# A change to a kernel

A Trainium2 kernel in raw Bass. Each change is traced through the code before it is run; then its result is given, and at the end why.

## The inputs

From the reference program:

~~~python
D_MODEL = 1024
BATCH = 1
SEQ = 512
DEPTH = 2
GRID_W = 64
CTX_LEN = 256
HEAD_DIM = 64
ATTN_DIM = D_MODEL // 2
N_Q_HEADS = ATTN_DIM // HEAD_DIM
N_KV_HEADS = N_Q_HEADS // 4
Q_PER_KV = N_Q_HEADS // N_KV_HEADS
KV_DIM = N_KV_HEADS * HEAD_DIM
GMLP_DIM = D_MODEL - ATTN_DIM
GMLP_GROUP_DIM = 128
N_GMLP_GROUPS = GMLP_DIM // GMLP_GROUP_DIM
CHUNK = 128
MIX_DIM = ATTN_DIM + GMLP_DIM
IN_DIM = ATTN_DIM + 2 * KV_DIM + 2 * GMLP_DIM
FF_DIM = 4 * D_MODEL
Q_BLOCK = 128
ROPE_THETA = 10000.0
EPS = 1e-6
N_MOD = 6
D_MIX = 1024
MLA_HEADS = 6
MLA_Q_RANK = 256
MLA_KV_RANK = 128
MLA_NOPE = 64
MLA_ROPE = 32
MLA_V = 64
POOL_WINDOWS = (2, 4, 8, 16)
POOL_GROUP = 64
POOL_WIDTH = POOL_GROUP * len(POOL_WINDOWS)
FOX_HEADS = 6
FOX_HEAD_DIM = 64
FOX_GATE_BIAS_INIT = 2.0
BLOCK_Q = 128
D_FF = 2816
IN_Q_A = MLA_Q_RANK
IN_KV_A = MLA_KV_RANK
IN_K_ROPE = MLA_ROPE
IN_POOL = POOL_WIDTH
IN_FOX_QKV = 3 * FOX_HEADS * FOX_HEAD_DIM
IN_FOX_F = FOX_HEADS
_drawn_inputs = setup_inputs
def setup_inputs(seed=0):
    out = dict(first_inputs(seed))
    for name, value in second_inputs(seed + 1).items():
        if name != "x":
            out[name + "_2"] = value
    return out
def setup_inputs(seed=0):
    import zlib
    import numpy as np
    out = dict(_drawn_inputs(seed))
    spreads = {}
    factors = {'ctx': 3.222,
     'norm1_g': 4.04,
     'q_norm_g': 8.0,
     'k_norm_g': 8.0,
     'gmlp_norm_g': 6.942,
     'b_spatial': 7.113,
     'norm2_g': 2.79,
     'ffn1_norm_2': 8.0,
     'mix_norm_2': 7.382,
     'q_a_norm_2': 8.0,
     'kv_a_norm_2': 21.626,
     'pool_scale_2': 8.0,
     'ffn2_norm_2': 8.0,
     'final_norm_2': 7.877}
    for name, (base, spread) in spreads.items():
        noise = np.random.default_rng([zlib.crc32(name.encode()), seed]).standard_normal(out[name].shape)
        drawn = base * np.exp(spread * noise) if base else spread * noise
        out[name] = __import__('jax').numpy.asarray(drawn.astype(out[name].dtype))
    for name, factor in factors.items():
        out[name] = (out[name] * factor).astype(out[name].dtype)
    return out
~~~

## The kernel

This version passes the check below. Parts that the changes do not touch are left out, as marked.

~~~python
import math
import numpy as np
import concourse.bass as bass
from concourse import mybir
F32 = mybir.dt.float32
F32R = mybir.dt.float32r
ALU = mybir.AluOpType
ACT = mybir.ActivationFunctionType
AX = mybir.AxisListType
P = 128
D = 1024
KD = D // P
T = 512
C = 256
TT = T // P
CT = C // P
EPS = 1e-6
L = 2
# ... lines 19 to 79 left out
def build_program(nc, a, out):
    from contextlib import ExitStack
    ctx = ExitStack()
    with ctx:
        slab = ctx.enter_context(nc.sbuf_tensor("slab", [P, 53120], F32))
        at = [nc.sbuf_base - 53120 * 4]
# ... lines 86 to 150 left out
        ps = ctx.enter_context(nc.psum_tensor("ps", [P, 8 * BANK], F32))
        ident = konst[:, K_IDENT:K_IDENT + P]
        def bank(b, n=BANK):
            return ps[:, b * BANK:b * BANK + n]
# ... lines 155 to 163 left out
        W = {"lat": T, "ctx": C}
        names = ("w_hi w_lo chunk_done z_taken gate_taken up_taken silu_ready relu_ready t_ready mid_hi mid_lo r_taken "
                 "sq_done sq_part sq_last rs_col rs_diag rs_cast sumsq sum_ready root_ready rstd_ready norm_t h_hi h_lo "
                 "warm_zero mod_used mod_taken mod_turned mod_added fd_free macc msum madd ws_turned ws_copied g_turned g_var g_root g_rs g_hat g_mixed gm_s gm_t gm_hi gm_lo "
                 "k_ms k_root k_rs k_n q_ms q_sum q_root q_rs q_rot q_fin k_his k_los q_his q_los v_turned v_copied "
# ... lines 169 to 173 left out
        dma_names = ("w_loaded0 w_loaded1 mod_loaded0 mod_loaded1 mod_loaded2 mod_loaded3 fd_loaded0 fd_loaded1 fd_loaded2 "
                     "ctx_loaded konst_loaded rows_loaded "
                     "x_loaded rope_loaded ws_loaded rf_loaded mla_loaded bd_loaded stored").split()
        S = {n: ctx.enter_context(nc.semaphore(n)) for n in names + dma_names}
# ... lines 178 to 182 left out
        for n in ("z_taken", "r_taken", "t_ready", "relu_ready", "mid_lo"):
# ... lines 184 to 196 left out
            def at(self, name, k):
                return self.base[name] + k
# ... lines 199 to 201 left out
            counts = dict(rs_col=1, rs_diag=sum(W[s] // P for s in sets), rs_cast=len(sets)) if compact else dict(rstd_ready=n)
            Stage("norm", dict(counts, sum_ready=1, root_ready=n, norm_t=KD * len(sets), h_hi=KD * len(sets),
                               h_lo=KD * len(sets)), sets=sets, a_col=a_col, b_col=b_col, to_h=to_h, block2=block2, compact=compact)
        def col(r):
            return lambda s, m: pc[:, r + m:r + m + 1]
        def no_shift(s, m):
            return zero_col[:, 0:1]
        Stage("setup", {})
        Stage("mod", {})
        for l in range(L):
            both = ("lat", "ctx")
            more = both if l < L - 1 else ("lat",)
            def a_col(i, l=l):
                return lambda s, m: gains[:, l, i, 0 if s == "lat" else 1, m:m + 1]
            def b_col(i, l=l):
                return lambda s, m: modv[:, l, 24 * i + m, (0 if s == "lat" else 1):(1 if s == "lat" else 2)]
            def gate(i, l=l):
# ... lines 219 to 225 stand in the diff
            for s in more[::-1]:
                nq = W[s] // P
                keys = C + T if s == "lat" else C
                U = 8 * nq
                groups = U * (2 if keys > BANK else 1)
                n_prep = 6 if s == "lat" else 8
                Stage("attention", dict(s_ready=U, s_max=U, p_exp=U, p_inv=U, p_norm=U, p_turned=groups, q_his=n_prep, q_los=n_prep,
                                        pt_act=groups // 2, pt_dve=groups // 2, pv_done=U // 2,
                                        ao_hi=4, ao_lo=4, gm_hi=4 * len(more) * (s == "lat"), gm_lo=4 * len(more) * (s == "lat")),
                      first=True, s=s, l=l, nq=nq, heads=8, qk=heads_qk, ahead=ahead, leads=s != "lat", last_keys=s == more[-1],
                      gm=[(s2, g) for s2 in more for g in range(4)] if s == "lat" else [])
                ahead = stages[-1]
            Stage("linear_r", dict(r_taken=8, sumsq=1, sq_part=1, sq_last=len(more)), 8, src="w_out", l=l, sets=more, gate=gate(0), group=None,
                  final=True, kt=KD, prep=None, block2=False)
            add_norm(more, a_col(1), b_col(1))
            for g in range(FF1_GROUPS):
                Stage("linear_sqrelu", dict(relu_ready=8, t_ready=8, mid_hi=8, mid_lo=8), 8, l=l, sets=more, group=g)
                last = g == FF1_GROUPS - 1
                ends = last and l == L - 1
                split_sq = len(more) * (last and not ends)
                Stage("linear_r", dict(r_taken=8, sumsq=1 * last, norm_t=8 * ends, h_hi=8 * ends, h_lo=8 * ends,
                                       sq_part=int(split_sq > 0), sq_last=split_sq), 8,
                      src="w_ff2", l=l, sets=more, gate=gate(1), group=g, final=last, kt=KD,
                      prep=(R_F1, hh_lat, hl_lat) if ends else None, block2=ends)
        lat = ("lat",)
        for l in range(L):
# ... lines 252 to 255 left out
            for part in ("ffn1", "mix", "ffn2"):
                if part == "mix":
                    Stage("linear_z2", dict(z_taken=16, sum_ready=1, root_ready=1, rstd_ready=1), 16, l=l, sets=lat)
# ... lines 259 to 264 left out
                    U = 12 * TT
                    Stage("attention", dict(s_ready=U, s_max=U, p_exp=U, p_inv=U, p_norm=U, p_turned=U, q_his=20, q_los=20, sel_done=6, o_zero=4, c_rows=4, c_lo=4, pt_act=U,
                                            pv_done=U // 2, ao_hi=6, ao_lo=6),
                          first=False, s="lat", l=l, nq=TT, heads=12, mixer=mixer, z2=z2, ahead=None, leads=False)
# ... lines 269 to 288 left out
        Stage("finish", dict(sum_ready=1, root_ready=1, rs_col=1, y_turned=1, y_copied=TT, y_scaled=TT))
# ... lines 290 to 317 left out
        for st in stages:
# ... lines 319 to 327 left out
        def feeds(st):
            return id(st) in feed_ends
# ... lines 330 to 362 left out
        k_rs = {"lat": scr[:, 5888:6400], "ctx": scr[:, 6400:6656]}
        def squares(t, s):
            if t == 2:
                return zt(4, s)
            if t == 3:
                return scr[:, 7424:7936] if s == "lat" else zt(5, s)
            if s == "lat":
                return scr[:, 9472:9984] if t == 1 else scr[:, 8960:9472]
            return scr[:, 256:512] if t == 1 else scr[:, 0:256]
        def z1_taken(t):
            return Z1_TILES.index(t) + 1
        def among_units(st, u):
            if not (st.first and st.last_keys):
                return None
            return ({1: "sums", 2: "biases", 3: "k0", 4: "hi", 5: "k1", 6: "rotate", 7: "turn", 8: "lo"} if st.l == 0 else
                    {1: "turn", 4: "k0", 6: "k1", 7: "hi", 9: "lo"}).get(u)
        def g_bank(g, s):
# ... lines 380 to 388 stand in the diff
        def q_scale(st, u):
            hd, qt = unit(st, u)
            t = qt + (TT if st.s == "ctx" else 0)
            return rq[:, t, hd:hd + 1]
        k_all = scr[:, 5120:5888]
        v_all = scr[:, 6656:7424].rearrange("p (t f) -> p t f", t=6)
        wq_b = scr[:, 0:1536].rearrange("p (k h m) -> p k h m", k=2, h=MLA_H)
        wkv_b = scr[:, 11392:12160].rearrange("p (a h f) -> p a h f", a=2, h=MLA_H)
        mla_kt = [scr[:, 1920 + 512 * i:2432 + 512 * i] for i in range(6)]
        mla_qt = [scr[:, 4992 + 512 * i:5504 + 512 * i] for i in range(6)]
        mla_sq = [scr[:, 8064 + 512 * i:8576 + 512 * i] for i in range(3)]
        mla_rs = [scr[:, 9600 + 512 * i:10112 + 512 * i] for i in range(2)]
        mla_tb = z[:, 10240:10752]
        pool_bd = scr[:, 11136:11392].rearrange("p (j m) -> p j m", j=2)
        ctx_hi, ctx_lo = ctx_scr[:, 0:2048], ctx_scr[:, 2048:4096]
        pool_a = ctx_lo[:, 0:1024].rearrange("p (j t) -> p j t", j=2)
        pool_b = ctx_lo[:, 1024:2048].rearrange("p (j t) -> p j t", j=2)
# ... lines 406 to 413 left out
        def att_pt(st, u, c0, c1):
            p0 = (8960 + 768 * (u % 4)) if st.first else 9088 + 512 * (u % 4)
            return scr[:, p0 + c0:p0 + c1]
# ... lines 417 to 465 left out
            return found
        def on_act(st, i):
            return i % 2 == 0 if st.first else True
        def copies(st, i, act):
            return sum(on_act(st, j) == act for j in range(i))
        def units_of(st):
            return st.heads * st.nq
        def steps(st, more):
            return range(units_of(st) + (0 if st.leads else more))
        def older(st, u, back):
            if u >= back:
                return (st, u - back) if u - back < units_of(st) else (None, 0)
            before = st.ahead
            if before and u - back + units_of(before) >= 0:
                return before, u - back + units_of(before)
            return None, 0
        def lag(st):
# ... lines 483 to 494 stand in the diff
            if r not in at:
                return None
            hd = 2 * pair + 2 + at.index(r)
            if st.first:
                if hd < st.heads:
                    return st.s, hd
                return ("lat", hd - st.heads) if st.s == "ctx" else None
            return hd if hd < st.heads else None
        def low_behind(st):
            return 2 if st.nq > 2 else 1
        def q_rows(s, hd):
            r = 64 * (hd % 2)
            q = q_hl[hd % 4]
            return zt(hd // 2, s)[r:r + 64, :], q[r:r + 64, 0:W[s]], q[64 - r:128 - r, 0:W[s]]
        def scr_tile(a0):
            return scr_r[:, a0:a0 + T]
        def split2(hd):
# ... lines 512 to 541 left out
        S_WIDE = 32
# ... lines 543 to 547 left out
        def next_split(u):
            if u < 0:
                return None
            c = 16 if u == S_WIDE - 1 else chunk_ends(u) and chunk_ends(u) + 1
# ... lines 552 to 577 left out
        with nc.Block() as block:
            @block.sync
            def _(sp):
# ... lines 581 to 613 left out
                for st in stages:
                    if st.kind == "setup":
# ... lines 616 to 619 left out
                        for t in range(TT):
                            sp.dma_start(z[:, t * D:(t + 1) * D], a["x"][0, t * P:(t + 1) * P, :]).then_inc(S["x_loaded"], 16)
                        mod_load(0)
                        for t in range(CT):
                            sp.dma_start(z[:, (TT + t) * D:(TT + t + 1) * D], a["ctx"][0, t * P:(t + 1) * P, :]
# ... lines 625 to 632 left out
                    elif st.kind == "linear_z":
# ... lines 634 to 637 left out
                        for c in range(2 if st.l == 0 else 0, st.chunks):
                            load_chunk(st, c, c % 2, KD, w[:, :, Z1_TILES[c] * P:(Z1_TILES[c] + 1) * P])
                            if c == 3:
                                if st.chunk0:
                                    sp.wait_ge(S["chunk_done"], st.chunk0)
                                sp.dma_start(ws_raw[:, :, :], a["w_spatial"][st.l].rearrange("g p q -> p g q")
                                             ).then_inc(S["ws_loaded"], 16)
                                for g in range(4):
                                    sp.dma_start(ws_bias[:, g, :], a["b_spatial"][st.l, g:g + 1, :].to_broadcast([P, P])
                                                 ).then_inc(S["ws_loaded"], 16)
                            if feeds(st):
                                load_pieces(st, c - 2)
                    elif st.kind == "linear_z2":
# ... lines 651 to 654 left out
                        for c in range(16):
# ... lines 656 to 679 left out
                            else:
                                t = Z2_TILES[c]
                                c0 = 128 * t if t < 3 else 416 + 128 * (t - 3)
                                load_chunk(st, c, c % 2, KD, w[:, :, c0:c0 + P])
                    elif st.kind == "linear_r":
# ... lines 685 to 687 left out
                        if feeds(st):
# ... lines 689 to 691 left out
                    elif st.kind == "linear_sqrelu":
                        w = rows_of(a["w_ff1"][st.l], 0, KD)
                        if feeds(st):
# ... lines 695 to 703 left out
                    elif st.kind == "finish":
                        for t in range(TT):
# ... lines 706 to 709 left out
                        sp.wait_ge(S["stored"], 16 * TT)
            @block.tensor
            def _(pe):
# ... lines 713 to 804 left out
                def column_sums(n, b):
                    pe.wait_ge(S["macc"], n + 1)
                    l, blk = feed_blocks[n]
                    for m in range(4):
                        for c in range(conds_of(l, blk)):
                            mm = nc.tensor.matmul(bank(b)[:, 2 * m + c:2 * m + c + 1], feed_acc(n, c)[:, m * P:(m + 1) * P],
                                                  one_col[:], start=True, stop=True)
                    mm.then_inc(S["msum"], 1)
# ... lines 813 to 821 left out
                def sums_of(st, banks, name):
                    if feeds(st):
                        pe.wait_ge(S[name], st.at(name, 7))
                        for n, b in zip(feed_ends[id(st)], banks):
                            if turned_sums(n):
                                turn_sums(st, n, name)
                            else:
                                column_sums(n, b)
# ... lines 830 to 836 left out
                def beside_units(st, u):
                    z2, mx = st.z2, st.mixer
                    c, part = chunk_of(u), u % PART
                    if c < len(Z2_TILES):
                        if part == 0:
                            pe.wait_ge(S["w_lo"], z2.chunk0 + c + 1)
                            pe.wait_ge(S["z_taken"], z2.at("z_taken", max(c, Z2_AHEAD - 1) if c > Z2_AHEAD else Z2_AHEAD - 1))
# ... lines 844 to 847 left out
                    if u == 1:
                        pe.wait_ge(S["z_taken"], z2.at("z_taken", Z2_AHEAD))
# ... lines 850 to 869 left out
                    if u in (19, 22, 25):
# ... lines 871 to 875 left out
                        for t in range(TT):
                            mm = nc.tensor.transpose(bank(1)[:, t * P:(t + 1) * P], zt(11 + j)[:, t * P:(t + 1) * P], ident)
                        mm.then_inc(S["fox_vt"], 1)
                    if u == S_WIDE - 2:
# ... lines 880 to 883 left out
                def rotate(i):
                    nc.tensor.matmul(bank(7), konst[:, K_ROT64:K_ROT64 + P], zt(i), start=True, stop=True
                                     ).then_inc(S["q_rot"], 1)
# ... lines 887 to 898 left out
                for st in stages:
                    if st.kind == "setup":
# ... lines 901 to 904 left out
                        def turn_x(i0, i1):
                            for i in range(i0, i1):
# ... lines 907 to 913 left out
                        pe.wait_ge(S["x_loaded"], 16 * TT)
                        turn_x(0, 2 * TT)
# ... lines 916 to 919 left out
                    elif st.kind == "mod":
# ... lines 921 to 938 left out
                        turn_x(2 * TT, 2 * (TT + CT))
                        block(1)
                        pe.wait_ge(S["x_copied"], 2 * (TT + CT))
# ... lines 942 to 954 left out
                    elif st.kind == "norm":
# ... lines 956 to 962 left out
                        if not feeds(linear[[x.chunk0 for x in linear].index(st.chunk0) - 1]):
# ... lines 964 to 977 left out
                    elif st.kind == "linear_z":
                        def free(c, s):
                            pe.wait_ge(S["z_taken"], c + (st.at("z_taken", 0) + s - 1))
                        def chunk(c, name):
                            hi, lo = h[name]
                            def before(k):
                                n = KD * (name == "ctx") + k + 1
                                pe.wait_ge(S["h_lo"], st.at("h_lo", n - 2 * KD))
                            return products(bank(up_banks[name] + c % 2, W[name]), c % 2, KD, hi, lo, W[name],
                                            before if c == 0 else None)
                        def g_turn(j):
                            for i, s, t in g_tiles(j, st.more):
                                mm = nc.tensor.transpose(g_bank(i, s)[:, t * P:(t + 1) * P], zt(10 + i, s)[:, t * P:(t + 1) * P], ident)
                            mm.then_inc(S["g_turned"], 1)
                        def g_mix(j):
                            pe.wait_ge(S["g_hat"], st.at("g_hat", j + 1))
                            for i, s, t in g_tiles(j, st.more):
# ... lines 995 to 1005 stand in the diff
                        for c in range(2):
                            pe.wait_ge(S["w_lo"], st.chunk0 + c + 1)
                            free(c, 0)
                        product_pair([bank(c, T) for c in range(2)], KD, hh_lat, hl_lat, T,
                                     lambda k: pe.wait_ge(S["h_lo"], st.at("h_lo", k + 1 - 2 * KD)))
                        for c, name in [(0, "ctx"), (1, "ctx")] + [(c, s) for c in range(2, 14) for s in st.more]:
                            if name == "lat":
                                pe.wait_ge(S["w_lo"], st.chunk0 + c + 1)
                                free(c, 0)
                            mm = chunk(c, name)
                            if name != (st.sets if c < 2 else st.more)[-1]:
                                continue
                            mm.then_inc(S["chunk_done"], 1)
                            if c == 2:
                                pe.wait_ge(S["z_taken"], st.at("z_taken", 2))
                                for s, b in (("lat", 2), ("ctx", 3)):
                                    mm = nc.tensor.matmul(bank(b, W[s]), konst[:, K_AVG64:K_AVG64 + P], squares(4, s),
                                                          start=True, stop=True)
                                mm.then_inc(S["k_ms"], 1)
                                for s, b in (("lat", 6), ("ctx", 7)):
                                    for t in range(W[s] // P):
                                        mm = nc.tensor.transpose(bank(b)[:, t * P:(t + 1) * P], zt(5, s)[:, t * P:(t + 1) * P], ident)
                                mm.then_inc(S["v_turned"], 1)
                            if c == 4:
                                pe.wait_ge(S["k_root"], st.at("k_root", 1))
                                pe.wait_ge(S["v_copied"], st.at("v_copied", 1))
                                pe.wait_ge(S["ws_loaded"], st.at("ws_loaded", 80))
                                for g in range(4):
                                    mm = nc.tensor.transpose(bank(2)[:, g * P:(g + 1) * P], ws_raw[:, g, :], ident)
                                mm.then_inc(S["ws_turned"], 1)
                                if feeds(st):
                                    column_sums(0, 7)
                            if c == 5:
                                pe.wait_ge(S["ws_copied"], st.at("ws_copied", 1))
                                g_turn(0)
                            if c == 6:
                                if feeds(st):
# ... lines 1043 to 1072 stand in the diff
                                pe.wait_ge(S["q_fin"], st.at("q_fin", 3))
                                rotate(2)
                        if not feeds(st):
                            pe.wait_ge(S["q_fin"], st.at("q_fin", 4))
                            rotate(3)
                    elif st.kind == "linear_z2":
                        mx = st.mixer
                        def h_ready(k):
                            pe.wait_ge(S["h_lo"], st.at("h_lo", k + 1 - KD))
                        for c in range(Z2_AHEAD):
                            pe.wait_ge(S["w_lo"], st.chunk0 + c + 1)
                            pe.wait_ge(S["z_taken"], st.at("z_taken", c - 1))
                            products(bank(c % 2), c % 2, KD, hh_lat, hl_lat, T, h_ready if c == 0 else None
                                     ).then_inc(S["chunk_done"], 1)
                            if c == 0:
                                norm_sum(st, {"lat": 4})
                            if c == 2:
# ... lines 1090 to 1129 left out
                    elif st.kind == "linear_r":
# ... lines 1131 to 1158 left out
                        elif tail(st):
                            run_linear(st, taken, down_banks, mid2, inputs="mid_lo", splits=[(0, 2, st.sets)])
                            for c in (2, 4, 6):
                                run_linear(st, taken, down_banks, mid2, splits=[(c, c + 2, st.sets)])
                                if c == 4:
                                    turn_y(st, range(4), range(TT))
# ... lines 1165 to 1171 left out
                        else:
                            run_linear(st, taken, down_banks, mid1 if st.src == "w_ff2" else mid2, inputs="mid_lo")
                        sums_of(st, (2, 6), "r_taken")
                    elif st.kind == "attention":
                        if st.first:
                            pe.wait_ge(S["z_taken"], st.at("z_taken", -1))
                            pe.wait_ge(S["gm_s"], st.at("gm_s", 0))
                            pe.wait_ge(S["v_copied"], st.at("v_copied", 0))
                        else:
                            pe.wait_ge(S["r_const"], 4)
                            pe.wait_ge(S["mla_vc"], st.mixer.at("mla_vc", 4))
                        U = st.heads * st.nq
                        def scores(u):
                            hd, qt = unit(st, u)
                            n = n_keys(st, qt)
                            if st.at("p_exp", u + 1 - s_depth(st, u)) > 0:
                                pe.wait_ge(S["p_exp"], st.at("p_exp", u + 1 - s_depth(st, u)))
# ... lines 1189 to 1195 stand in the diff
                                    pe.wait_ge(S["q_los"], st.at("q_los", hd - 1))
                                    pe.wait_ge(S["k_los"], st.qk.at("k_los", 2 + 2 * (hd // 4)))
                                q = q_hl[hd % 4][:, qt * P:(qt + 1) * P]
                                for c0 in range(0, n, BANK):
                                    c1 = min(n, c0 + BANK)
                                    nc.tensor.matmul(dst[:, c0:c1], q, k_hi[:, hd // 4, c0:c1], start=True, stop=False)
                                    mm = nc.tensor.matmul(dst[:, c0:c1], q, k_lo[hd // 4][:, c0:c1], start=False, stop=True)
                            else:
                                if qt == 0:
                                    pe.wait_ge(S["q_los"], st.at("q_los", 2 * hd - 2))
                                    if hd >= MLA_H:
                                        f = hd - MLA_H
                                        pe.wait_ge(S["sel_done"], st.at("sel_done", f + 1))
                                        if f < 4:
                                            pe.wait_ge(S["c_rows"], st.at("c_rows", f + 1))
                                            pe.wait_ge(S["c_lo"], st.at("c_lo", f + 1))
                                r1 = MLA_D if hd < MLA_H else P
# ... lines 1213 to 1234 left out
                        def values(st, v):
# ... lines 1236 to 1243 left out
                            if st.first and pair == 1 and qt == 0:
                                pe.wait_ge(S["q_fin"], st.qk.at("q_fin", 5))
# ... lines 1246 to 1253 left out
                            for kt in range(nk):
                                for r in range(2):
# ... lines 1256 to 1259 left out
                                    else:
                                        c0 = kt * P + 64 * r
                                        val = zt(11 + (hd - MLA_H) // 2)[:, c0:c0 + 64]
# ... lines 1263 to 1266 left out
                        for u in steps(st, lag(st) + 2):
                            if u < U:
                                scores(u)
                                if among_units(st, u) == "sums":
                                    pe.wait_ge(S["q_fin"], st.qk.at("q_fin", 4))
                                    column_sums(3, 7)
# ... lines 1273 to 1283 left out
                    elif st.kind == "finish":
                        pe.wait_ge(S["sumsq"], st.at("sumsq", 0))
                        for t in range(TT):
# ... lines 1287 to 1292 left out
            def _(act):
# ... lines 1294 to 1319 left out
                def prepare(qk, s, hd):
                    if s == "lat":
                        act.wait_ge(S["q_fin"], qk.at("q_fin", 2 + hd // 2))
                    else:
                        act.wait_ge(S["z_taken"], qk.at("z_taken", z1_taken(hd // 2)))
# ... lines 1325 to 1339 left out
                def beside_units(st, u):
# ... lines 1341 to 1356 left out
                    if u == S_WIDE:
# ... lines 1358 to 1363 left out
                def prepare2(st, hd):
# ... lines 1365 to 1373 left out
                    else:
                        act.wait_ge(S["z_taken"], st.z2.at("z_taken", 12 + 2 * ((hd - MLA_H) // 2) - 1))
# ... lines 1376 to 1387 left out
                for st in stages:
                    if st.kind == "setup":
# ... lines 1390 to 1413 left out
                        def take_x(i0, i1):
                            for i in range(i0, i1):
                                act.wait_ge(S["x_turned"], i + 1)
                                t, k0 = i // 2, 4 * (i % 2)
                                dst = x_lat[:, k0:k0 + 4, t * P:(t + 1) * P] if t < TT else \
                                    x_ctx[:, k0:k0 + 4, (t - TT) * P:(t - TT + 1) * P]
# ... lines 1420 to 1423 left out
                        take_x(0, 2 * TT)
# ... lines 1425 to 1441 left out
                        act.wait_ge(S["x_copied"], 2 * TT)
                        square_x("lat", 0)
                        take_x(2 * TT, 2 * (TT + CT))
                        act.wait_ge(S["x_copied"], 2 * (TT + CT))
# ... lines 1446 to 1463 left out
                    elif st.kind == "linear_z2":
                        deferred_root(st)
                        mx = st.mixer
                        for c in range(Z2_AHEAD):
                            if c == 1:
                                act.wait_ge(S["rf_loaded"], mx.at("rf_loaded", 48))
                            if 1 <= c <= 3:
                                act.wait_ge(S["z_taken"], st.at("z_taken", c))
# ... lines 1472 to 1494 left out
                    elif st.kind == "linear_z":
                        up_banks = {"lat": 0, "ctx": 4}
                        def hat(j):
                            act.wait_ge(S["g_rs"], st.at("g_rs", j + 1))
                            for n, (g, s, t) in enumerate(g_tiles(j, st.more)):
                                o = nc.scalar.activation(zt(10 + g, s)[:, t * P:(t + 1) * P], g_bank(g, s)[:, t * P:(t + 1) * P],
                                                         ACT.Identity, bias=gmu[:, n, :], scale=grs[:, n, :])
                            o.then_inc(S["g_hat"], 1)
                        def g_root(j):
                            n = len(g_tiles(j, st.more))
                            act.wait_ge(S["g_var"], st.at("g_var", j + 1))
                            nc.scalar.activation(grs[:, 0:n, :], grs[:, 0:n, :], ACT.Sqrt).then_inc(S["g_root"], 1)
                        for c in range(st.chunks):
                            if c < 13:
                                split(st.chunk0 + c + 2, c % 2, KD if c < 12 else next_kt(st))
                            if c == 3:
                                act.wait_ge(S["k_ms"], st.at("k_ms", 1))
                                root(k_rs["lat"], bank(2))
                                root(k_rs["ctx"], bank(3, C)).then_inc(S["k_root"], 1)
                                act.wait_ge(S["v_turned"], st.at("v_turned", 1))
                                nc.scalar.activation(v_all[:, 2:6, :].rearrange("p t f -> p (t f)"), bank(6), ACT.Copy)
                                nc.scalar.activation(v_all[:, 0:2, :].rearrange("p t f -> p (t f)"), bank(7, C), ACT.Copy
                                                     ).then_inc(S["v_copied"], 1)
# ... lines 1518 to 1524 stand in the diff
                            sets = st.sets if c < 2 else st.more
                            for name in sets:
                                b = bank(up_banks[name] + c % 2, W[name])
                                if t < 4:
                                    o = nc.scalar.activation(zt(t, name), b, ACT.Identity, scale=pc[:, R_QK + st.l:R_QK + st.l + 1])
                                else:
                                    o = nc.scalar.activation(zt(t, name), b, ACT.Gelu_apprx_tanh if t >= 6 else ACT.Copy)
                            if t <= 4:
                                if t == 2:
                                    act.wait_ge(S["q_fin"], st.at("q_fin", 1))
                                for name in sets:
                                    o = nc.scalar.activation(squares(t, name), bank(up_banks[name] + c % 2, W[name]), ACT.Square)
                            o.then_inc(S["z_taken"], 1)
                            if c == 4:
                                act.wait_ge(S["ws_turned"], st.at("ws_turned", 1))
                                nc.scalar.activation(ws_t.rearrange("p g q -> p (g q)"), bank(2), ACT.Copy
# ... lines 1541 to 1543 left out
                            if c in (8, 9):
                                kv = c - 8
                                act.wait_ge(S["q_fin"], st.at("q_fin", 1))
# ... lines 1547 to 1549 left out
                            if c == 12:
                                if feeds(st):
                                    act.wait_ge(S["fd_free"], 16)
                                for hd in range(2):
                                    prepare(st, "ctx" if "ctx" in st.more else "lat", hd)
# ... lines 1555 to 1613 left out
                    elif st.kind == "attention":
# ... lines 1615 to 1626 left out
                        for u in steps(st, lag(st) + 3):
# ... lines 1628 to 1645 left out
                            if st.first and u >= 3 and u % 2 and u // 2 <= len(st.gm):
                                s2, g = st.gm[u // 2 - 1]
                                act.wait_ge(S["gm_t"], st.qk.at("gm_t", g + 1))
# ... lines 1649 to 1658 left out
                        if not st.leads:
                            take_out(st, st.heads // 2 - 1)
                    elif st.kind == "finish":
                        use_table(ACT.Sqrt)
                        act.wait_ge(S["sum_ready"], st.at("sum_ready", 1))
                        root(rs_col[:, 0:TT], bank(y_bank(3, 1))[:, Y_SUMS:Y_SUMS + TT]).then_inc(S["root_ready"], 1)
                        act.wait_ge(S["rs_col"], st.at("rs_col", 1))
                        act.wait_ge(S["y_turned"], st.at("y_turned", 0))
                        for t in range(TT):
# ... lines 1668 to 1670 left out
            def _(dve):
# ... lines 1672 to 1763 left out
                def take_z2(z2, c):
                    dve.wait_ge(S["chunk_done"], z2.chunk0 + c + 1)
                    t = Z2_TILES[c]
                    if 5 <= t < 8:
                        nc.vector.scalar_tensor_tensor(zt(t), bank(c % 2 if c < Z2_AHEAD else 0), HD ** -0.5, rstd2, ALU.mult,
                                                       ALU.mult).then_inc(S["z_taken"], 1)
                    else:
                        nc.vector.tensor_tensor(zt(t), bank(c % 2 if c < Z2_AHEAD else 0), rstd2, ALU.mult
                                                ).then_inc(S["z_taken"], 1)
                def ahead_of_unit(st, u):
                    c = chunk_ends(u)
                    if c is not None:
                        take_z2(st.z2, c)
                        if c == len(Z2_TILES) - 1:
                            nc.vector.memset(marks[:, 0:1], 0.0).then_inc(S["z_taken"], 1)
                def beside_units(st, u):
# ... lines 1780 to 1794 left out
                    if u == S_WIDE + 2:
# ... lines 1796 to 1801 left out
                def turn(qk, i, n, dst):
                    dve.wait_ge(S["q_rot"], qk.at("q_rot", n + 1))
                    if n:
                        dve.wait_ge(S["q_fin"], qk.at("q_fin", n))
# ... lines 1806 to 1808 left out
                    nc.vector.tensor_tensor(dst, zt(i), tmp, ALU.add).then_inc(S["q_fin"], 1)
# ... lines 1810 to 1815 left out
                for st in stages:
# ... lines 1817 to 1901 left out
                    elif st.kind == "linear_z":
                        add_biases()
                        def g_stats(j, first, last):
                            tiles = g_tiles(j, st.more)
# ... lines 1906 to 1915 left out
                        def g_rstd(j):
                            n = len(g_tiles(j, st.more))
                            dve.wait_ge(S["g_root"], st.at("g_root", j + 1))
                            link(nc.vector.reciprocal(grs[:, 0:n, :], grs[:, 0:n, :]))
                            nc.vector.scalar_tensor_tensor(gmu[:, 0:n, :], mv[:, 0:n, 0:1], -1.0, grs[:, 0:n, :], ALU.mult, ALU.mult
                                                           ).then_inc(S["g_rs"], 1)
                        def scaled(j):
                            dve.wait_ge(S["g_mixed"], st.at("g_mixed", j + 1))
                            for g in (2 * j, 2 * j + 1):
                                for s in st.more:
                                    nt = W[s] // P
                                    o = nc.vector.scalar_tensor_tensor(
                                        zt(10 + g, s).rearrange("p (t c) -> p t c", t=nt),
                                        g_bank(g, s).rearrange("p (t c) -> p t c", t=nt),
                                        pc[:, R_GM + 4 * st.l + g:R_GM + 4 * st.l + g + 1],
                                        ws_bias[:, g:g + 1, :].to_broadcast([P, nt, P]), ALU.mult, ALU.add)
                            o.then_inc(S["gm_s"], 1)
                        def modulation_done(n, b):
# ... lines 1934 to 1939 stand in the diff
                            if c < 13:
                                split(st.chunk0 + c + 2, c % 2, KD if c < 12 else next_kt(st))
                            if c == 4:
                                dve.wait_ge(S["k_root"], st.at("k_root", 1))
                                nc.vector.reciprocal(k_rs["lat"], k_rs["lat"])
                                nc.vector.reciprocal(k_rs["ctx"], k_rs["ctx"]).then_inc(S["k_rs"], 1)
                                dve.wait_ge(S["k_rs"], st.at("k_rs", 1))
                                gk = pc[:, R_QK + 2 + st.l:R_QK + 3 + st.l]
                                nc.vector.scalar_tensor_tensor(zt(4), zt(4), gk, k_rs["lat"], ALU.mult, ALU.mult
                                                               ).then_inc(S["k_n"], 1)
                                nc.vector.scalar_tensor_tensor(k_part("ctx"), zt(4, "ctx"), gk, k_rs["ctx"], ALU.mult, ALU.mult
                                                               ).then_inc(S["k_n"], 1)
                                modulation_done(0, 7)
                            if c == 5:
                                dve.wait_ge(S["rope_loaded"], 16)
                                dve.wait_ge(S["g_turned"], st.at("g_turned", 1))
                                g_stats(0, 0, half)
                            if c == 6:
                                g_stats(0, half, 2 * half)
                                turn(st, 4, 0, k_part("lat"))
# ... lines 1960 to 1978 stand in the diff
                                dve.wait_ge(S["q_root"], st.at("q_root", 1))
                                x = q_scales(st.more, 0, 4)
                                nc.vector.reciprocal(x, x).then_inc(S["q_rs"], 1)
                            if c == 12:
                                scaled(1)
                                turn(st, 2, 3, zt(2))
                                for hd in range(2):
                                    prepare(st.at("q_his", hd + 1), "ctx" if "ctx" in st.more else "lat", hd)
                    elif st.kind == "linear_z2":
                        deferred_rstd(st)
                        mx = st.mixer
                        u2 = z[:, 3 * T:5 * T].rearrange("p (j t) -> p j t", j=2)
                        ft = zt(15)[0:FOX_H, :]
                        def normed(k, r, rs):
                            nc.vector.scalar_tensor_tensor(zt(k), zt(k), pc[:, r:r + 1], rs, ALU.mult, ALU.mult
                                                           ).then_inc(S["mla_n"], 1)
                        for c in range(Z2_AHEAD):
# ... lines 1996 to 2004 left out
                            if c == 7:
                                dve.wait_ge(S["z_taken"], st.at("z_taken", 4))
# ... lines 2007 to 2033 left out
                    elif st.kind == "linear_r":
                        add_biases()
                        def pair(c, nkt):
                            for s in range(2):
                                if feeds(st):
# ... lines 2039 to 2066 left out
                        if feeds(st):
# ... lines 2068 to 2072 left out
                    elif st.kind == "linear_sqrelu":
                        add_biases()
                        def pair(c, nkt):
                            for s in range(2):
                                if feeds(st):
# ... lines 2078 to 2090 left out
                        if feeds(st):
# ... lines 2092 to 2117 left out
                    elif st.kind == "attention":
# ... lines 2119 to 2131 left out
                        for u in steps(st, lag(st) + 3):
                            if not st.first:
                                ahead_of_unit(st, u)
                            if u < U:
# ... lines 2136 to 2139 left out
                                if st.first:
                                    if u == 0:
                                        dve.wait_ge(S["q_rs"], st.at("q_rs", 0))
# ... lines 2143 to 2179 left out
                        if not st.leads:
                            lower_out(st, st.heads // 2 - 1)
                    elif st.kind == "finish":
                        dve.wait_ge(S["root_ready"], st.at("root_ready", 1))
                        nc.vector.reciprocal(rs_col[:, 0:TT], rs_col[:, 0:TT]).then_inc(S["rs_col"], 1)
                        dve.wait_ge(S["rs_col"], st.at("rs_col", 1))
                        for t in range(TT):
                            dve.wait_ge(S["y_turned"], st.at("y_turned", int(t == TT - 1)))
# ... lines 2188 to 2190 left out
            def _(pool):
# ... lines 2192 to 2207 left out
                nc.gpsimd.memset(marks[:, 3:4], 0.0).then_inc(S["z_taken"], 2)
# ... lines 2209 to 2212 left out
                for st in stages:
# ... lines 2214 to 2224 left out
                    elif st.kind == "linear_z":
                        for g in range(4):
                            pool.wait_ge(S["gm_s"], st.at("gm_s", 1 + g // 2))
                            pool.wait_ge(S["z_taken"], st.at("z_taken", z1_taken(6 + g)))
                            for s in st.more:
                                o = nc.gpsimd.tensor_tensor(zt(6 + g, s), zt(10 + g, s), zt(6 + g, s), ALU.mult)
                            o.then_inc(S["gm_t"], 1)
# ... lines 2232 to 2249 left out
                    elif st.kind == "linear_z2":
# ... lines 2251 to 2256 left out
                        pool.wait_ge(S["z_taken"], st.at("z_taken", 6))
# ... lines 2258 to 2285 left out
~~~

## The check

Each version is built for the chip and then run in the instruction-level simulator with its race detector on. The run must end, and the outputs must be finite and agree with the reference within bounds. A version can fail by a data race, a semaphore race, a deadlock, NaN or inf, wrong values, a read of memory that it has not written, or a refusal by the build. The simulator fills memory that was never written with NaN and refuses most reads of bytes that still belong to an earlier tile.

## Change 1, to the kernel above

~~~diff
--- before.py
+++ after.py
@@ -219,7 +219,7 @@
                 return lambda s, m: modv[:, l, bass.ds(24 * i + 16 + m, 1), 0 if s == "lat" else 1]
             add_norm(both, a_col(0), b_col(0))
             Stage("linear_z", dict(z_taken=14, ws_turned=1, ws_copied=1, g_turned=2, g_var=2, g_root=2, g_rs=2, g_hat=2, g_mixed=2,
-                                   gm_s=2, gm_t=4, ws_loaded=80, k_ms=1, k_root=1, k_rs=1, k_n=2, q_ms=1, q_sum=1, q_root=1, q_rs=1, q_rot=5, q_fin=5,
+                                   gm_s=2, gm_t=4, ws_loaded=80, k_ms=1, k_root=1, k_rs=1, k_n=2, q_ms=3, q_sum=3, q_root=1, q_rs=1, q_rot=5, q_fin=5,
                                    k_his=4, k_los=4, q_his=2, q_los=2, v_turned=1, v_copied=1), 14, w="w_in", l=l, sets=both, more=more)
             heads_qk = stages[-1]
             ahead = None
@@ -380,9 +380,10 @@
             return bank((2, 6)[g % 2]) if s == "lat" else ps[:, 3 * BANK + C * (g % 2):3 * BANK + C * (g % 2) + C]
         def g_tiles(j, sets):
             return [(2 * j + i, s, t) for i in range(2) for s in sets for t in range(W[s] // P)]
+        Q_SUMS = 64
         def q_sums(b, sets, i0, i1):
             nt = TT + CT * ("ctx" in sets)
-            return bank(b)[:, 0:8 * nt].rearrange("p (t h) -> p t h", h=8)[:, :, 2 * i0:2 * i1]
+            return bank(b)[:, Q_SUMS:Q_SUMS + 8 * nt].rearrange("p (t h) -> p t h", h=8)[:, :, 2 * i0:2 * i1]
         def q_scales(sets, i0, i1):
             nt = TT + CT * ("ctx" in sets)
             return rq[:, 0:nt, 2 * i0:2 * i1]
@@ -483,12 +484,14 @@
             return 3 if st.first else 4
         def s_slot(st, u, n):
             if st.first:
-                b = 2 * ((u + 1) % 2)
+                b = (u + 2) % 4 if st.leads else 2 * ((u + 1) % 2)
             else:
                 b = 2 + u % 2 if u < S_WIDE else u % 4
             return ps[:, b * BANK:b * BANK + n]
         def s_depth(st, u):
-            return 2 if st.first or u < S_WIDE else 4
+            if st.first:
+                return 4 if st.leads else 2
+            return 2 if u < S_WIDE else 4
         def prepares(st, u):
             pair, r = divmod(u, 2 * st.nq)
             at = ((1, 3) if st.nq > 2 else (0, 2)) if st.first or pair > 1 else (3, 5)
@@ -995,11 +998,12 @@
                                 mm = nc.tensor.matmul(g_bank(i, s)[:, t * P:(t + 1) * P], zt(10 + i, s)[:, t * P:(t + 1) * P],
                                                       ws_t[:, i, :], start=True, stop=True)
                             mm.then_inc(S["g_mixed"], 1)
-                        def q_squares():
+                        def q_squares(i0, i1):
+                            pe.wait_ge(S["z_taken"], st.at("z_taken", z1_taken(i1 - 1)))
                             for s in st.more:
                                 for t in range(W[s] // P):
-                                    for i in range(4):
-                                        c0 = 8 * (t + TT * (s == "ctx")) + 2 * i
+                                    for i in range(i0, i1):
+                                        c0 = Q_SUMS + 8 * (t + TT * (s == "ctx")) + 2 * i
                                         mm = nc.tensor.matmul(bank(7)[:, c0:c0 + 2], squares(i, s)[:, t * P:(t + 1) * P],
                                                               konst[:, K_AVG64:K_AVG64 + P:HD], start=True, stop=True)
                             mm.then_inc(S["q_ms"], 1)
@@ -1043,30 +1047,31 @@
                                     pe.wait_ge(S["madd"], 2)
                                 pe.wait_ge(S["k_n"], st.at("k_n", 2))
                                 rotate(4)
-                            if c == 7 and feeds(st):
+                            if c == 7:
                                 pe.wait_ge(S["q_fin"], st.at("q_fin", 1))
-                                column_sums(1, 7)
+                                if feeds(st):
+                                    column_sums(1, 7)
+                                q_squares(0, 1)
                             if c == 8:
                                 g_mix(0)
                                 if feeds(st):
                                     pe.wait_ge(S["madd"], 3)
-                                pe.wait_ge(S["q_fin"], st.at("q_fin", 1))
-                                pe.wait_ge(S["z_taken"], st.at("z_taken", z1_taken(0)))
+                                pe.wait_ge(S["q_sum"], st.at("q_sum", 1))
                                 rotate(0)
                             if c == 9:
                                 pe.wait_ge(S["gm_s"], st.at("gm_s", 1))
                                 g_turn(1)
+                                pe.wait_ge(S["q_fin"], st.at("q_fin", 2))
                                 if feeds(st):
-                                    pe.wait_ge(S["q_fin"], st.at("q_fin", 2))
                                     column_sums(2, 7)
+                                q_squares(1, 2)
                             if c == 10:
                                 if feeds(st):
                                     pe.wait_ge(S["madd"], 4)
-                                pe.wait_ge(S["q_fin"], st.at("q_fin", 2))
-                                pe.wait_ge(S["z_taken"], st.at("z_taken", z1_taken(3)))
-                                q_squares()
+                                pe.wait_ge(S["q_sum"], st.at("q_sum", 2))
+                                q_squares(2, 4)
                             if c == 11:
-                                pe.wait_ge(S["q_sum"], st.at("q_sum", 1))
+                                pe.wait_ge(S["q_sum"], st.at("q_sum", 3))
                                 rotate(1)
                             if c == 12:
                                 g_mix(1)
@@ -1189,7 +1194,7 @@
                             if not st.first and u in (S_WIDE, S_WIDE + 1):
                                 pe.wait_ge(S["z_taken"], st.z2.at("z_taken", len(Z2_TILES)))
                             dst = s_slot(st, u, n)
-                            if st.first and u == 1:
+                            if st.first and u == (2 if st.leads else 1):
                                 pe.wait_ge(S["z_taken"], st.at("z_taken", 0))
                             if st.first:
                                 if qt == 0:
@@ -1518,7 +1523,7 @@
                             if c in (7, 11):
                                 g_root((c - 7) // 4)
                             if c == 11:
-                                act.wait_ge(S["q_sum"], st.at("q_sum", 1))
+                                act.wait_ge(S["q_sum"], st.at("q_sum", 3))
                                 root(q_scales(st.more, 0, 4), q_scales(st.more, 0, 4)).then_inc(S["q_root"], 1)
                             act.wait_ge(S["chunk_done"], st.chunk0 + c + 1)
                             t = Z1_TILES[c]
@@ -1934,6 +1939,9 @@
                             if feeds(st):
                                 due.append((feed_ends[id(st)][n], b))
                                 add_biases()
+                        def take_sums(n, i0, i1):
+                            dve.wait_ge(S["q_ms"], st.at("q_ms", n))
+                            nc.vector.tensor_copy(q_scales(st.more, i0, i1), q_sums(7, st.more, i0, i1)).then_inc(S["q_sum"], 1)
                         half = len(g_tiles(0, st.more)) // 2
                         for c in range(st.chunks):
                             add_pieces(st, c)
@@ -1960,19 +1968,20 @@
                             if c == 7:
                                 g_rstd(0)
                                 modulation_done(1, 7)
+                                take_sums(1, 0, 1)
                             if c == 8:
                                 dve.wait_ge(S["ws_loaded"], st.at("ws_loaded", 80))
                                 scaled(0)
                                 turn(st, 0, 1, zt(0))
                             if c == 9:
                                 modulation_done(2, 7)
+                                take_sums(2, 1, 2)
                                 dve.wait_ge(S["g_turned"], st.at("g_turned", 2))
                                 g_stats(1, 0, half)
                                 lower_k(st, 0)
                             if c == 10:
                                 g_stats(1, half, 2 * half)
-                                dve.wait_ge(S["q_ms"], st.at("q_ms", 1))
-                                nc.vector.tensor_copy(q_scales(st.more, 0, 4), q_sums(7, st.more, 0, 4)).then_inc(S["q_sum"], 1)
+                                take_sums(3, 2, 4)
                             if c == 11:
                                 g_rstd(1)
                                 turn(st, 1, 2, zt(1))
~~~

### Trace

1. The hunks in order.
- Stage counts: `q_ms` and `q_sum` go from 1 to 3.
- `q_sums` moves from columns 0 up to columns `Q_SUMS`=64 up of its bank.
- `s_slot`/`s_depth`: the leading (ctx) attention stage uses banks 2, 3, 0, 1 with depth 4, instead of banks 2 and 0 with depth 2.
- `q_squares(i0, i1)`: gains a range, a `z_taken` wait and the column offset.
- PE c=7..11: one batch of head sums becomes three, in bank 7, with new `q_sum` waits.
- PE scores: the `z_taken` wait moves from u=1 to u=2 for the leading stage.
- ACT c=11: waits for `q_sum` 3.
- DVE: `take_sums` is added at c=7, 9 and 10.

2. Score banks, leading stage. With nq=2, U=16. `b = (u + 2) % 4` gives u=0:2, 1:3, 2:0, 3:1, 4:2, and for the last units 12:2, 13:3, 14:0, 15:1. Each unit has n at most 256 columns, so it fits one bank. `scores(u)` waits for `p_exp` at u-3, so u=4 waits for count 1, which is exp of unit 0, the last user of bank 2. Unit 15 waits for 12, which is exp of unit 11, the user of bank 1. The ring closes.

3. Handover to the lat stage. Does its u=0 overwrite live scores? It takes banks 2-3 (768 keys) and waits at base-1, that is 15 ctx exps, through unit 14. Banks 2 and 3 last held units 12 and 13. Its u=1 takes banks 0-1 and waits for all 16. Both are covered.

4. First use after linear_z. Chunk 12 is in bank 0 and chunk 13 in bank 1. The stage opens with `z_taken` at -1 and `gm_s` at 0. Bank 3, now used by u=1, held the ctx g tiles, whose reader `scaled(1)` is covered by `gm_s`. Bank 0 is first used at u=2 and bank 1 at u=3, behind `z_taken` at 0, which now stands at u==2. In layer 1 the lat stage does not lead and keeps u==1. This closes. The statistics rings of the softmax are in lines left out.

5. Semaphore counts. PE increments `q_ms` at c=7, 9 and 10: 3. DVE increments `q_sum` three times. ACT's root and PE's `rotate(1)` wait for 3. The Stage counts agree, so bases for layer 1 shift by 3 for both names.

6. Columns. With both sets nt=6: q_sums covers 64..111. Write column `Q_SUMS + 8*(t + TT*ctx) + 2*i`, e.g. t=1 of ctx, i=3: 64+40+6=110, two columns, 110..111. The read `[:, :, 2*i0:2*i1]` for (0,1) takes heads 0..1, written by i=0; (1,2) takes 2..3; (2,4) takes 4..7. `rq` gets the same heads. All 8 heads are written before the root. Shapes match, and a DVE read of fp32 PSUM is legal. Every matmul has start and stop, so cleared written-bits harm nothing.

7. Hang at c=7? `q_squares(0, 1)` waits for `z_taken` at `z1_taken(0)`, formerly waited at c=8. If tile 0 were chunk 8, PE would wait on itself; `Z1_TILES` is left out, so this is undecided. `q_fin` 1 comes from the DVE turn at c=6, fed by `rotate(4)`, issued earlier. DVE `take_sums(1)` follows `modulation_done(1, 7)`, both fed by PE c=7. No printed cycle.

8. Bank 7 between batches. `rotate(0)` at c=8 overwrites the bank; it waits for `madd` 3 and `q_sum` 1, so both DVE readers are done. At c=9 PE waits for `q_fin` 2, the turn's reader of `rotate(0)`. At c=10 it waits for `madd` 4 and `q_sum` 2. At c=11 it waits for `q_sum` 3. All of these hold.

9. Inside c=7 in the feeding stage. PE: `column_sums(1, 7)` writes columns 0..7 of bank 7, its last matmul incrementing `msum`; then `q_squares(0, 1)` writes columns 64 up of the same bank. DVE: `modulation_done(1, 7)` puts bank 7 in `due` and calls `add_biases()`, the consumer of those sums, then `take_sums`. Is there an edge between the sums' read and the new PE writes? PE between the two calls waits only for `z_taken`, an ACT increment for tile 0. `madd` 3, the signal that DVE has consumed the sums, is waited on only at c=8. In the other direction, DVE waits for `q_ms` only in `take_sums`, after `modulation_done`. So once `msum` fires, DVE may read bank 7 columns 0..7 while PE writes columns 64..105 on all 128 partitions.

10. Do disjoint columns rescue it? The Trainium skill's PSUM page says two engines on one bank × quadrant at once collide even at different addresses, disjoint columns included, and that guarding must be by bank. The offset of 64 separates bytes, not banks. In the old code `q_squares` in c=10 stood behind `madd` 4, and the rotations behind `madd` too, so no such pair existed at these places.

11. c=9 repeats it: `column_sums(2, 7)` then `q_squares(1, 2)`, with `modulation_done(2, 7)` on DVE in between and `madd` 4 waited on only at c=10. The only intervening wait is `z_taken` of tile 1. The body of `add_biases` is left out, but its input is the bank it is handed.

12. SBUF inputs. squares(0) lat is scr 8960:9472, also squares(4); the latter's reader is the c=2 `k_ms` matmul. The new reads come earlier than before, so later overwrites gain room. `zt(0)` for `rotate(0)` is covered by the c=7 `z_taken` wait; `zt(1)` by that at c=9.

13. Weighing. Score ring, counts and head slices hold up. The fault expected is the unordered PE write and DVE read of PSUM bank 7 at c=7, again at c=9. Bytes do not overlap, so the outcome depends on the check judging by bank. A pass remains possible if only bytes are compared. The forecast is a race on the bank.

Verdict before the run: it fails with a data race (chance of passing: 36 in 100).

### Result

The version failed with a data race.

~~~text
PsumBankConflict: PSUM bank conflict (core 0): DVE READ(ps) and the earlier PE WRITE(ps) both use PSUM bank 7, partitions 0-31, and nothing orders them: the earlier instruction is PE instruction #555 and engine DVE is only synchronized with PE instructions through #549.
Prior Instruction I-2036 :  PE Matmult out=[dt.float32@ps_set+3688:[[4096, 128], [1, 2]]] in=[dt.float32@konst_78_set+512:[[1024, 128], [64, 2]], dt.float32@scr_62_set+128:[[12288, 128], [1, 128]]] start_tensor_calc=True stop_tensor_calc=True tile_size=(128, 128) tile_position=(0, 0)  update:S[q_ms]++1
Current Instruction I-16337 : DVE TensorTensor wait:S[msum]>=2 out=[dt.float32@modv_83_set+40:[[192, 128], [1, 8]]] in=[dt.float32@ps_set+3584:[[4096, 128], [1, 8]], dt.float32@bmod_82_set+20:[[96, 128], [1, 4], [0, 2]]] op=AluOpType.add  update:S[madd]++1
~~~

## Trying a fix

Step 9 found it. PE #555 is the last of the six `q_squares(0, 1)` matmuls (column 3688 - 3584 = 104); #549 is the `column_sums(1, 7)` matmul behind `msum` 2. Step 11's twin needs the same cure: put the squares before the `msum` increment.

~~~diff
--- before.py
+++ after.py
@@ -1050,7 +1050,7 @@
                             if c == 7:
                                 pe.wait_ge(S["q_fin"], st.at("q_fin", 1))
+                                q_squares(0, 1)
                                 if feeds(st):
                                     column_sums(1, 7)
-                                q_squares(0, 1)
                             if c == 8:
                                 g_mix(0)
@@ -1063,7 +1063,7 @@
                                 g_turn(1)
                                 pe.wait_ge(S["q_fin"], st.at("q_fin", 2))
+                                q_squares(1, 2)
                                 if feeds(st):
                                     column_sums(2, 7)
-                                q_squares(1, 2)
                             if c == 10:
                                 if feeds(st):
~~~

With the squares first, `msum` covers both groups of writes, so DVE reads bank 7 only after PE has finished there. PE's next writes wait for `madd` and `q_sum`. No count changes. `msum` now also depends on `z_taken` for tile 0 at c=7, but `take_sums` needed that anyway. The remaining risk is a second fault hidden so far in the four-bank score ring, whose softmax statistics are left out. A pass is more likely than not. Chance of passing: 77 in 100.

The patched version passed the check.

The run confirms the order at c=7 and c=9 together; neither swap was tested alone, and the patched version was not run on a chip. In the patched order `q_ms` fires before the matmuls of `column_sums`, so in the feeding stage `take_sums` is safe only because DVE has already waited for `msum` in `add_biases`; that body is left out, and the pass bears it out. The patch cures the fault with no new wait and keeps the three batches and the score ring. It gives up the overlap of DVE's modulation add with the squares' matmuls: `msum` now also stands behind `z_taken` of tile 0.

## Why change 1 failed

The deciding rule is in the check's message and on the PSUM page of the Trainium skill: accesses of two engines to one bank and quadrant need an order, even at disjoint columns. Before the change `q_squares` ran only at c=10, behind `madd` 4, and at c=8 `rotate(0)` stood behind `madd` 3. A chip would be harmed too if the accesses overlap in time: the page gives `PSUM_COLLISION`, status 1004 and wrong read data.

The trace in hindsight. The forecast was right. Step 9 decided it, with the missing edge and the columns "64..105"; the write in the message is the end of that range. Step 10 supplied the bank rule, and the result settles the doubt in step 13 whether "only bytes are compared". Steps 9 and 10 hold. The c=9 twin in step 11 is not named by the message; the printed order shows the same missing edge there, and the patched version closes it with `q_squares(1, 2)` first. Step 7 left `Z1_TILES` open; the patched version keeps the same `z_taken` waits at c=7 and c=9, and its pass settles that no hang arises there. Steps 4, 9 and 11 noted or relied on left-out bodies (the softmax rings in step 4, `add_biases` in steps 9 and 11); the message confirms the bank 7 read, and the pass showed no fault in the rings.

To carry over. When extra matmuls are placed in a PSUM bank and quadrant after others whose semaphore releases a VectorE or ScalarE reader of it, check that the reader also waits for the added matmuls or that TensorE waits for the reader; separate columns of the bank do not order them.
